# A change to a kernel

A Trainium2 kernel in raw Bass. Each change is traced through the code before it is run; then its result is given, and at the end why.

## The inputs

From the reference program:

~~~python
D_MODEL = 1024
BATCH = 1
SEQ = 256
DEPTH = 2
HEAD_DIM = 64
ROPE_THETA = 10000.0
EPS = 1e-6
F32 = jnp.float32
A_HEADS = 4
MOBA_BLOCK = 256
MOBA_TOPK = 3
MOBA_QCHUNK = 32
B_HEADS = 4
IDX_HEADS = 8
IDX_DIM = 64
DSA_TOPK_MAX = 256
DSA_QCHUNK = 64
C_HEADS = 4
C_VDIM = 2 * HEAD_DIM
DIFF_QCHUNK = 128
N_GROUPS = 4
EXPERTS_PER_GROUP = 8
N_EXPERTS = N_GROUPS * EXPERTS_PER_GROUP
EXPERT_TOPK = 2
D_EXPERT = 512
MOE_BLOCK = 256
A_W = A_HEADS * HEAD_DIM
B_W = B_HEADS * HEAD_DIM
C_QK_W = C_HEADS * HEAD_DIM
C_W = C_HEADS * C_VDIM
IN_SIZES = (A_W, A_W, A_W, B_W, B_W, B_W, IDX_HEADS * IDX_DIM, IDX_DIM, IDX_HEADS,
            C_QK_W, C_QK_W, C_QK_W, C_QK_W, C_W, D_MODEL, D_MODEL, D_MODEL)
D_IN = 3 * A_W + 3 * B_W + IDX_HEADS * IDX_DIM + IDX_DIM + IDX_HEADS + 4 * C_QK_W + C_W + 3 * D_MODEL
kernel_name = 'hybrid_moba_dsa_diffattn_hiermoe'
_drawn_inputs = setup_inputs
def setup_inputs(seed: int = 0) -> dict:
    key = jax.random.key(seed)
    ks = jax.random.split(key, 20)
    def nrm(k, shape, scale):
        return jax.random.normal(k, shape, F32) * scale
    return {
        'x': nrm(ks[0], (BATCH, SEQ, D_MODEL), 1.0),
        'norm_attn': 1.0 + nrm(ks[1], (DEPTH, D_MODEL), 0.02),
        'w_in': nrm(ks[2], (DEPTH, D_MODEL, D_IN), D_MODEL ** -0.5),
        'qk_gain': 1.0 + nrm(ks[3], (DEPTH, 6, HEAD_DIM), 0.02),
        'idx_k_gain': 1.0 + nrm(ks[4], (DEPTH, IDX_DIM), 0.02),
        'diff_lambda': nrm(ks[5], (DEPTH, 4, HEAD_DIM), 0.1),
        'diff_subln_gain': 1.0 + nrm(ks[6], (DEPTH, C_VDIM), 0.02),
        'w_proj_a': nrm(ks[7], (DEPTH, A_W, D_MODEL), A_W ** -0.5),
        'w_proj_b': nrm(ks[8], (DEPTH, B_W, D_MODEL), B_W ** -0.5),
        'w_proj_c': nrm(ks[9], (DEPTH, C_W, D_MODEL), C_W ** -0.5),
        'w_out': nrm(ks[10], (DEPTH, D_MODEL, D_MODEL), D_MODEL ** -0.5),
        'norm_ffn': 1.0 + nrm(ks[11], (DEPTH, D_MODEL), 0.02),
        'w_group': nrm(ks[12], (DEPTH, D_MODEL, N_GROUPS), D_MODEL ** -0.5),
        'b_group': nrm(ks[13], (DEPTH, N_GROUPS), 0.01),
        'w_router': nrm(ks[14], (DEPTH, D_MODEL, N_EXPERTS), D_MODEL ** -0.5),
        'b_router': nrm(ks[15], (DEPTH, N_EXPERTS), 0.01),
        'w_e_gate': nrm(ks[16], (DEPTH, N_EXPERTS, D_MODEL, D_EXPERT), D_MODEL ** -0.5),
        'w_e_up': nrm(ks[17], (DEPTH, N_EXPERTS, D_MODEL, D_EXPERT), D_MODEL ** -0.5),
        'w_e_down': nrm(ks[18], (DEPTH, N_EXPERTS, D_EXPERT, D_MODEL), D_EXPERT ** -0.5),
    }
def setup_inputs(seed=0):
    import zlib
    import numpy as np
    out = dict(_drawn_inputs(seed))
    spreads = {}
    factors = {'b_group': 8.101, 'b_router': 2.94}
    for name, (base, spread) in spreads.items():
        noise = np.random.default_rng([zlib.crc32(name.encode()), seed]).standard_normal(out[name].shape)
        drawn = base * np.exp(spread * noise) if base else spread * noise
        out[name] = jnp.asarray(drawn.astype(out[name].dtype))
    for name, factor in factors.items():
        out[name] = (out[name] * factor).astype(out[name].dtype)
    return out
~~~

## The kernel

This version passes the check below. Parts that the changes do not touch are left out, as marked.

~~~python
from contextlib import ExitStack
import concourse.bass as bass
from concourse import mybir
P = 128
T = 256
NT = T // P
D = 1024
KD = D // P
DEPTH = 2
HD = 64
EPS = 1e-6
SCALE = HD ** -0.5
NHEAD = 4
IDX_HEADS = 8
TOPK = min(256, T // 4)
CV = 2 * HD
NG = 4
EPG = 8
NE = NG * EPG
FE = 512
KF = FE // P
NR = NG + NE
D_IN = 6728
GATES = D_IN - 3 * D
RING = 10
W = 512
FULL = D_IN // W
TAIL = D_IN - FULL * W
QKV = GATES // W
MIX_RING = 2
MIX_SLABS = FULL + 1 + 4
QUARTERS = 4 * MIX_SLABS
QW = KD * W // 4
QBUFS = 4
LEAD = QBUFS - 1
BRANCH0 = 4 * (FULL + 1)
OUT0 = BRANCH0 + 8
PAIRS = NE // 2
PAIR_SLABS = 6
PASS_SLABS = PAIRS * PAIR_SLABS
BODY = 5
BODIES = PAIRS // BODY
REST = PAIRS - BODY * BODIES
ROUNDS = BODY * PAIR_SLABS // RING
PASS_LOADS = [len(range(k, PASS_SLABS, RING)) for k in range(RING)]
SLOTS = 64
NEG = -1e30
TAKEN = -3e38
QA, VA, QB, VB, QI, KI, WI, Q1, K1, VC = 0, 512, 768, 1280, 1536, 2048, 2112, 2120, 2632, 3144
GROUPS = [
# ... lines 51 to 57 left out
NGROUPS = len(GROUPS)
ROOTS = [0, 1, 3, 4]
NSUM = 33
NSETS = 8
T_QA, T_KA, T_QB, T_KB, T_QI, T_KI, T_Q1, T_Q2, T_K1, T_K2 = 0, 2, 4, 6, 8, 12, 0, 2, 4, 6
T_CHUNKS = 13
T_GROUP = [(0, 4), (4, 4), (8, 4), (12, 1), (0, 4), (4, 4)]
MAPS = [("idx", t, T_QI + 2 * g, None) for t in range(NT) for g in range(2)]
# ... lines 66 to 68 left out
NIDX = 4
SOFT = len(MAPS) - NIDX
UNIT_OF = {}
# ... lines 72 to 74 left out
UNITS = len(UNIT_OF)
V_OF = {"A": VA, "B": VB, "C2": VC}
O_OF = {"A": 0, "B": 256, "C2": 512}
def _order():
    steps = []
    def piece(*chunks):
        steps.extend(("quarter", 4 * s + 2 * half + i) for s, half in chunks for i in range(2))
    def step(*names):
        steps.extend(names)
# ... lines 84 to 120 left out
ORDER = _order()
def trunk(nc, x, norm_attn, w_in, qk_gain, idx_k_gain, diff_lambda, diff_subln_gain, w_proj_a,
          w_proj_b, w_proj_c, w_out, norm_ffn, w_group, b_group, w_router, b_router,
          w_e_gate, w_e_up, w_e_down, c_square, c_rope, c_causal, c_row, c_lam, out):
    F = mybir.dt.float32
    FR = mybir.dt.float32r
    I32 = mybir.dt.int32
    U32 = mybir.dt.uint32
    ALU = mybir.AluOpType
    ACT = mybir.ActivationFunctionType
    AX = mybir.AxisListType
    ctx = ExitStack()
    with ctx:
        def sb(name, shape, dt=F):
            return ctx.enter_context(nc.sbuf_tensor(name, shape, dt))
        def sem(name):
            return ctx.enter_context(nc.semaphore(name))
        ring = [sb(f"ring{k}", [P, KD * W]) for k in range(3)]
        ring.append(nc.alloc_sbuf_tensor_at("ring3", [P, KD * W], F, offset=nc.sbuf_base))
        o_hi = sb("o_hi", [P, KD, T], FR)
        o_lo = sb("o_lo", [P, KD, T], FR)
        w_hi = nc.alloc_sbuf_tensor_at("w_hi", [P, QBUFS, QW], FR, offset=nc.sbuf_base)
        ring.append(sb("ring4", [P, KD * W]))
        w_lo = nc.alloc_sbuf_tensor_at("w_lo", [P, QBUFS, QW], FR, offset=nc.sbuf_base)
        ring.append(sb("ring5", [P, KD * W]))
        ring.append(nc.alloc_sbuf_tensor_at("ring6", [P, KD * W], F, offset=nc.sbuf_base))
        h_hi = sb("h_hi", [P, KD, T], FR)
        h_lo = sb("h_lo", [P, KD, T], FR)
        QKV_LEFT = NT * GATES - KD * W
        GATES_LEFT = NT * 3 * D + T_CHUNKS * T - 2 * KD * W
        ring.append(nc.alloc_sbuf_tensor_at("ring7", [P, KD * W], F, offset=nc.sbuf_base + 4 * QKV_LEFT))
        ring.append(nc.alloc_sbuf_tensor_at("ring8", [P, KD * W], F, offset=nc.sbuf_base + 4 * (NT * GATES + KD * W + GATES_LEFT)))
        ring.append(nc.alloc_sbuf_tensor_at("ring9", [P, KD * W], F, offset=nc.sbuf_base + 4 * NT * GATES))
        qkv = sb("qkv", [P, NT, GATES])
        gates = sb("gates", [P, NT, 3 * D])
        m_hi = nc.alloc_sbuf_tensor_at("m_hi", [P, NT, KD, P], FR, offset=nc.sbuf_base)
        qkT = sb("qkT", [P, T_CHUNKS, T])
        xres = sb("xres", [P, NT, D])
        m_lo = nc.alloc_sbuf_tensor_at("m_lo", [P, NT, KD, P], FR, offset=nc.sbuf_base)
        xs = sb("xs", [P, NT, KD, P])
# ... lines 161 to 168 left out
        ident, tri, ones = square[:, 0, :], square[:, 1, :], square[:, 2, :]
# ... lines 170 to 172 left out
        iota64, limits = row[:, 0:64], row[:, 64:67]
# ... lines 174 to 221 left out
        chosen = sb("chosen", [P, NT, NE])
        rank = sb("rank", [P, NT, NE + 2])
        wt = sb("wt", [P, NT, NE + 2])
        count = sb("count", [P, NE])
        cmax = sb("cmax", [P, 1])
        over = sb("over", [P, 3])
        npf = sb("npf", [P, 1])
        npass = sb("npass", [P, 1], I32)
# ... lines 230 to 244 left out
        pick = one_hots[:, 0:256].rearrange("q (t s) -> q t s", t=NT)
        pickw = one_hots[:, 256:512].rearrange("q (t s) -> q t s", t=NT)
        pickwT = one_hots[:, 1024:1280].rearrange("q (t s) -> q t s", t=NT)
        bank = [ctx.enter_context(nc.psum_tensor(f"bank{b}", [P, 512], F)) for b in range(8)]
        x_in = sem("x_in")
# ... lines 250 to 258 left out
        NORMS = 2
# ... lines 260 to 262 left out
        xs_act = sem("xs_act")
        xs_dve = sem("xs_dve")
# ... lines 265 to 270 left out
        quarter_mm = sem("quarter_mm")
# ... lines 272 to 297 left out
        branch_used = sem("branch_used")
# ... lines 299 to 310 left out
        rank_mm = sem("rank_mm")
        routed = sem("routed")
        pick_ready = sem("pick_ready")
        gather_mm = sem("gather_mm")
        xgT_ready = sem("xgT_ready")
        silu_done = sem("silu_done")
        hid_ready = sem("hid_ready")
# ... lines 318 to 324 left out
        y_dve = sem("y_dve")
        combined = sem("combined")
        x_act = sem("x_act")
        x_dve = sem("x_dve")
        stored = sem("stored")
        past_wait = sem("past_wait")
        SMALLS = 8
        x_view = x.rearrange("b (t p) d -> p (b t) d", p=P)
        out_view = out.rearrange("b (t p) d -> p (b t) d", p=P)
        def counter(eng, tag):
            passes = eng.alloc_register(f"passes_{tag}")
            eng.reg_mov(passes, 0)
            return passes
        def count_of(eng, passes):
            return eng.snap(passes, min_val=0, max_val=4 * DEPTH)
        def wait_apart(eng, signal, value):
            eng.wait_ge(signal, value)
            eng.sem_inc(past_wait, 1)
        def loads_up_to(slot, n):
            return sum(3 if m in (FULL + 1, FULL + 2) else 1 for m in range(n + 1) if m % MIX_RING == slot)
        MIX_LOADS = [loads_up_to(slot, MIX_SLABS - 1) for slot in range(RING)]
        def slot_of(n):
            return n % MIX_RING
        HT_ORDER = ([(t, h) for h in range(2) for t in range(NT)], [(t, h) for t in range(NT) for h in range(2)])
        def chunked(tile):
            return tile.rearrange("q c p -> q p c")
        def place_free(eng, passes, b, n):
            eng.wait_ge(slab_credit, PASS_SLABS * passes + BODY * PAIR_SLABS * b + n + 1)
        def pass_begins(eng, passes, k):
            eng.wait_ge(slab_credit, PASS_SLABS * passes + k + 1 + RING * PASS_LOADS[k] - PASS_SLABS)
        def pair_slab(j, k):
            return (PAIR_SLABS * j + k) % RING, (PAIR_SLABS * j + k) // RING
        def wait_mix_slab(eng, n, L, p0):
            eng.wait_ge(slab_loaded[slot_of(n)],
                        16 * (MIX_LOADS[slot_of(n)] * L + PASS_LOADS[slot_of(n)] * p0 + loads_up_to(slot_of(n), n)))
        EARLY = {11: 2}
        def score_bank(m):
            return 6 if m in (1, 3) else 2
        block = ctx.enter_context(nc.Block())
        @block.sync
        def _(sp):
            sp.dma_start(xres[:, :, :], x_view).then_inc(x_in, 16)
            passes = counter(sp, "sp")
            with sp.Fori(0, DEPTH) as L:
                p0 = count_of(sp, passes)
                def load_expert(pair, j, k):
                    w = (w_e_gate, w_e_up, w_e_down)[k // 2]
                    slot = pair_slab(j, k)[0]
                    sp.dma_start(ring[slot][:, :], w[L, 2 * pair + k % 2, :, :].rearrange("(p c) n -> p (c n)", p=P)).then_inc(slab_loaded[slot], 16)
# ... lines 374 to 388 left out
                for n in range(1, MIX_SLABS):
# ... lines 390 to 418 left out
                    else:
                        h = n - FULL - 3
                        sp.dma_start(ring[k][:, :].rearrange("q (c n) -> q c n", c=4),
                                     w_out[L, D // 2 * h:D // 2 * h + D // 2, :].rearrange("(c p) n -> p c n", p=P)).then_inc(slab_loaded[k], 16)
                def load_pairs(passes, b, count, first=0):
                    for n in range(first, count * PAIR_SLABS):
                        place_free(sp, passes, b, n)
                        load_expert(BODY * b + n // PAIR_SLABS, n // PAIR_SLABS, n % PAIR_SLABS)
                def load_pass(passes):
                    load_pairs(passes, 0, BODY, RING)
                    with sp.Fori(1, BODIES) as b:
                        load_pairs(passes, b, BODY)
                    load_pairs(passes, BODIES, REST)
                for slot, signal, value in ((3, quarter_mm, QUARTERS * L + OUT0),
                                            (0, lo_done, QUARTERS * L + OUT0 + 4),
                                            (9, branch_used, 6 * (L + 1)),
                                            (1, lo_done, QUARTERS * (L + 1)),
                                            (4, quarter_mm, QUARTERS * (L + 1)),
                                            (5, quarter_mm, QUARTERS * (L + 1)),
                                            (8, quarter_mm, QUARTERS * (L + 1))):
                    wait_apart(sp, signal, value)
                    load_expert(slot // PAIR_SLABS, slot // PAIR_SLABS, slot % PAIR_SLABS)
                load_pass(p0)
                wait_apart(sp, routed, L + 1)
                n = sp.value_load(npass[0:1, 0:1], min_val=1, max_val=4)
                with sp.If(n > 1):
# ... lines 445 to 447 left out
                            load_expert(k // PAIR_SLABS, k // PAIR_SLABS, k % PAIR_SLABS)
                        load_pass(p0 + more)
                sp.reg_add(passes, passes, n)
            sp.wait_ge(x_act, DEPTH + 1)
            sp.wait_ge(x_dve, DEPTH + 1)
            sp.dma_start(out_view, xres[:, :, :]).then_inc(stored, 16)
            sp.wait_ge(stored, 16)
        @block.tensor
        def _(pe):
            pe.sem_inc(slab_credit, RING)
            pe.wait_ge(square_in, 16)
            passes = counter(pe, "pe")
            with pe.Fori(0, DEPTH) as L:
                p0 = count_of(pe, passes)
                def transpose_x(n):
                    for t, h in HT_ORDER[n]:
                            if h == 0 and n == 0:
                                pe.wait_ge((xs_act, xs_dve)[t], L + 1)
                            elif h == 0:
                                pe.wait_ge(xs_mixed, NT * L + t + 1)
                            for c in range(4):
                                mm = nc.tensor.transpose(bank[4 + 2 * t + h][:, P * c:P * c + P], xs[:, t, 4 * h + c, :], ident)
                            mm.then_inc(hT_mm, 1)
                transpose_x(0)
                def parts(out, n, lhs_hi, lhs_lo, col, w, start, stop):
                    hi, lo = w_hi[:, n % QBUFS, col:col + w], w_lo[:, n % QBUFS, col:col + w]
                    nc.tensor.matmul(out, lhs_hi, hi, start=start, stop=False)
                    nc.tensor.matmul(out, lhs_hi, lo, start=False, stop=False)
                    return nc.tensor.matmul(out, lhs_lo, hi, start=False, stop=stop)
                def quarter(n):
                    s, qc = n // 4, n % 4
                    w = W if s < FULL else TAIL
                    pe.wait_ge(lo_done, QUARTERS * L + n + 1)
                    for t in range(NT):
                        if n == 0 and t == 0:
                            pe.wait_ge(x_act, L + 1)
                        if n in (0, 2):
                            pe.wait_ge(hT_ready, 4 * NORMS * L + n + t + 1)
                        if qc == 0:
                            pe.wait_ge(in_evac, NT * ((FULL + 1) * L + s) + t + 1)
                        for c in range(2):
                            k = 2 * qc + c
                            mm = parts(bank[t][:, 0:w], n, h_hi[:, k, P * t:P * t + P], h_lo[:, k, P * t:P * t + P],
                                       w * c, w, k == 0, k == KD - 1)
                        if t == 0 and qc == 3:
                            mm.then_inc(in_mm, 1)
                    mm.then_inc(quarter_mm, 1)
                def heads():
                    for t in range(NT):
                        pe.wait_ge(heads_ready, NT * L + t + 1)
                        for h in range(2):
                            for j in range(4):
                                mm = nc.tensor.transpose(bank[4 + 2 * t + h][:, P * j:P * j + P], xs[:, t, 4 * h + j, :], ident)
                            mm.then_inc(oT_mm, 1)
                turned = [0]
                def turn(g):
                    pe.wait_ge(rotated, NGROUPS * L + g + 1)
                    k0, nk = T_GROUP[g]
                    if turned[0]:
                        pe.wait_ge(qkT_act, (NGROUPS * NT) * L + turned[0])
                    for t in range(NT):
                        for j in range(nk):
                            col = GROUPS[g][0] + P * j
                            src = ki2[:, t, :] if g == 3 else qkv[:, t, col:col + P]
                            mm = nc.tensor.transpose(bank[4 + t][:, P * j:P * j + P], src, ident)
                        mm.then_inc(qkT_mm, 1)
                    turned[0] += NT
# ... lines 515 to 531 left out
                def probs(m):
                    kind, t, _, _ = MAPS[m]
                    u = UNIT_OF[m]
                    src = sprob[(m - 1) % 2 if kind == "C2" else m % 2]
                    if kind == "C2":
                        pe.wait_ge(prob_ready, 2 * L + t + 1)
                    else:
                        pe.wait_ge(exp_done, SOFT * L + m - NIDX + 1)
                    for b in range(t + 1):
                        for h in range(NHEAD):
                            mm = nc.tensor.transpose(bank[4 + b][:, P * h:P * h + P], src[h][:, P * b:P * b + P], ident)
                        mm.then_inc(probT_mm, 1)
# ... lines 544 to 585 left out
                def turn_merged(h):
                    pe.wait_ge(branch_used, 6 * L + 3 * h + 3)
                    for t in range(NT):
                        for j in range(4):
                            mm = nc.tensor.transpose(bank[(6, 0)[h] + t][:, P * j:P * j + P],
                                                     merged[:, t, W * h + P * j:W * h + P * j + P], ident)
                        mm.then_inc(mT_mm, 1)
                def out_quarter(n):
                    k = n - OUT0
                    pe.wait_ge(lo_done, QUARTERS * L + n + 1)
                    if k % 4 == 0:
                        pe.wait_ge(mT_lo, 4 * L + k // 2 + 2)
                    for t in range(NT):
                        for h in range(2):
                            mm = parts(bank[4 + 2 * t + h][:, :], n, m_hi[:, t, k, :], m_lo[:, t, k, :], W * h, W, k == 0, k == KD - 1)
                        if t == 0 and k == KD - 1:
                            mm.then_inc(out_mm, 1)
                    mm.then_inc(quarter_mm, 1)
# ... lines 604 to 637 left out
                def pair_steps(ps, b, j, pairs):
                        def loaded(k):
                            slot, times = pair_slab(j, k)
                            pe.wait_ge(slab_loaded[slot], 16 * (MIX_LOADS[slot] * (L + 1) + PASS_LOADS[slot] * (p0 + ps) + ROUNDS * b + times + 1))
                        def slab(k):
                            return ring[pair_slab(j, k)[0]]
                        pe.wait_ge(pick_ready, L + (p0 + ps) * (PAIRS + 1) + BODY * b + j + 1)
                        for c in range(KD):
                            for t in range(NT):
# ... lines 647 to 658 left out
                                                          slab(2 * m + e)[:, W * c:W * c + W], start=c == 0, stop=c == KD - 1)
                                    if c == KD - 1:
                                        mm.then_inc(slab_credit, 1)
                        for t in range(NT):
                            mm = nc.tensor.transpose(bank[6][:, P * t:P * t + P], pickw[:, t, :], ident)
                        mm.then_inc(pickwT_mm, 1)
                        pe.wait_ge(hid_ready, pairs + 1)
# ... lines 666 to 685 left out
                        for h in range(2):
                            pe.wait_ge((y_act, y_dve)[h], pairs + 1)
                            for t in range(NT):
                                mm = nc.tensor.matmul(bank[2 * t + h][:, :], pickwT[:, t, :], ysb[:, W * h:W * h + W],
                                                      start=False, stop=True, skip_group_check=True)
                        mm.then_inc(combined, 1)
                with pe.Fori(0, n_pass) as ps:
                    with pe.Fori(0, BODIES) as b:
# ... lines 694 to 699 left out
        def _(act):
# ... lines 701 to 703 left out
            act.dma_start(causal[:, :, :], c_causal).then_inc(consts_in, 16)
            act.dma_start(row[:, :], c_row).then_inc(consts_in, 16)
            act.dma_start(lamc[:, :, :], c_lam).then_inc(consts_in, 16)
            act.wait_ge(x_dve, 1)
            act.wait_ge(x_in, 16)
            passes = counter(act, "act")
            def root_table():
                nc.scalar.activation(unread[:, :], eps[:, :], ACT.Sqrt)
            nc.scalar.activation(chunked(xs[:, 0, :, :]), xres[:, 0, :].rearrange("q (p c) -> q p c", c=KD), ACT.Copy).then_inc(xs_act, 1)
            act.sem_inc(x_act, 1)
            with act.Fori(0, DEPTH) as L:
                p0 = count_of(act, passes)
                def roots_of_squares(n, scratch):
                    for t in range(NT):
                        nc.scalar.activation(scratch, xres[:, t, :], ACT.Square, accum_out=ssq[:, t:t + 1]).then_inc(squared, 1)
                        act.wait_ge(squared, NT * (NORMS * L + n) + t + 1)
                    nc.scalar.activation(rt[:, :], ssq[:, :], ACT.Sqrt, bias=eps[:, 0:1], scale=1.0 / D).then_inc(rooted, 1)
                def split_hi(n):
                    wait_mix_slab(act, n // 4, L, p0)
                    if n >= QBUFS:
                        act.wait_ge(quarter_mm, QUARTERS * L + n - QBUFS + 1)
                    w = QW if n // 4 != FULL else 2 * TAIL
                    nc.scalar.activation(w_hi[:, n % QBUFS, 0:w], ring[slot_of(n // 4)][:, w * (n % 4):w * (n % 4) + w], ACT.Copy).then_inc(hi_done, 1)
                split_hi(0)
                act.wait_ge(x_act, L + 1)
                act.wait_ge(x_dve, L + 1)
                roots_of_squares(0, qkv_flat[:, 0:D])
                for n in range(1, LEAD):
                    split_hi(n)
                def quarter(n):
                    if n % 4 == 3:
                        chunk_out(n // 4, 0)
                        chunk_out(n // 4, 1)
                    if n + LEAD < QUARTERS:
                        split_hi(n + LEAD)
                def chunk_out(s, t):
                    w = W if s < FULL else TAIL
                    if t == 0:
                        act.wait_ge(in_mm, (FULL + 1) * L + s + 1)
                    else:
                        act.wait_ge(quarter_mm, QUARTERS * L + 4 * s + 4)
                    if (s, t) == (0, 0):
                        act.wait_ge(rstd_ready, NORMS * L + 1)
                    src = bank[t]
                    if (s, t) == (11, 0):
                        wait_apart(act, rotated, NGROUPS * (L + 1))
                    if s < QKV:
                        nc.scalar.activation(qkv[:, t, W * s:W * s + w], src[:, 0:w], ACT.Copy, scale=rstd[:, t:t + 1]).then_inc(in_evac, 1)
                    elif s == QKV:
                        v = GATES - QKV * W
                        nc.scalar.activation(qkv[:, t, W * s:GATES], src[:, 0:v], ACT.Copy, scale=rstd[:, t:t + 1])
                        nc.scalar.activation(gates[:, t, 0:W - v], src[:, v:W], ACT.Tanh, scale=half_rstd[:, t:t + 1]).then_inc(in_evac, 1)
                    else:
                        nc.scalar.activation(gates[:, t, W * s - GATES:W * s - GATES + w], src[:, 0:w], ACT.Tanh, scale=half_rstd[:, t:t + 1]).then_inc(in_evac, 1)
                def roots(g):
                    _, sets, per, _, h0, _ = GROUPS[g]
                    nh = sets * per if g < 4 else NSUM - h0
                    act.wait_ge(sums_ready, len(ROOTS) * L + ROOTS.index(g) + 1)
                    nc.scalar.activation(hrt[:, :, h0:h0 + nh], hss[:, :, h0:h0 + nh], ACT.Sqrt,
                                         bias=eps[:, 0:1], scale=1.0 / HD).then_inc(roots_ready, 1)
                turned = [0]
                def turn(g):
                    k0, nk = T_GROUP[g]
                    for t in range(NT):
                        turned[0] += 1
                        act.wait_ge(qkT_mm, NGROUPS * NT * L + turned[0])
                        nc.scalar.activation(qkT[:, k0:k0 + nk, P * t:P * t + P],
                                             bank[4 + t][:, 0:P * nk].rearrange("q (j s) -> q j s", j=nk), ACT.Copy).then_inc(qkT_act, 1)
# ... lines 772 to 790 left out
                def probs(m):
                    u = UNIT_OF[m]
                    act.wait_ge(probT_mm, 9 * L + (3 * u) // 2 + 1)
                    nc.scalar.activation(probT[u][:, 0, :, :].rearrange("q h t -> q (h t)"), bank[4][:, :], ACT.Copy).then_inc(probT_act, 1)
                def values(m):
                    kind, t, _, _ = MAPS[m]
                    if (kind, t) == ("C2", NT - 1):
                        act.wait_ge(oss_ready, NT * (L + 1))
                        nc.scalar.activation(ort[:, :, :], oss[:, :, :], ACT.Sqrt, bias=eps[:, 0:1], scale=1.0 / CV).then_inc(ort_ready, 1)
                def out_hi(signal_in, value, dst, src, scale, signal_out):
                    act.wait_ge(signal_in, value)
                    nc.scalar.activation(dst, src[:, :].rearrange("q (j s) -> q j s", j=4), ACT.Copy, scale=scale).then_inc(signal_out, 1)
                def heads():
                    for t in range(NT):
                        for h in range(2):
                            out_hi(oT_mm, 4 * L + 2 * t + h + 1, o_hi[:, 4 * h:4 * h + 4, P * t:P * t + P], bank[4 + 2 * t + h], 1.0, oT_hi)
                def exp_lambda():
                    act.wait_ge(ldot_ready, L + 1)
                    nc.scalar.activation(lexp[:, :], ldot[:, :], ACT.Exp).then_inc(lexp_ready, 1)
# ... lines 810 to 833 left out
                nc.scalar.activation(eexp[:, :], edif[:, :], ACT.Exp).then_inc(eexp_ready, 1)
                wait_apart(act, routed, L + 1)
                n_pass = act.value_load(npass[0:1, 0:1], min_val=1, max_val=4)
                with act.Fori(0, n_pass) as ps:
                    with act.Fori(0, PAIRS) as i:
# ... lines 839 to 841 left out
                        act.wait_ge(pickwT_mm, pairs + 1)
                        nc.scalar.activation(pickwT.rearrange("q t s -> q (t s)"), bank[6][:, 0:T], ACT.Copy).then_inc(pickwT_ready, 1)
                        act.wait_ge(hidT_mm, 2 * pairs + 1)
                        nc.scalar.activation(hidT[:, 0:2, :].rearrange("q c s -> q (c s)"), bank[4][:, 0:2 * P], ACT.Copy).then_inc(hidT_act, 1)
                        act.wait_ge(down_mm, pairs + 1)
                        nc.scalar.activation(ysb[:, 0:W], bank[7][:, :], ACT.Copy).then_inc(y_act, 1)
                root_table()
                act.wait_ge(combined, (p0 + n_pass) * PAIRS)
                for h in range(2):
                    last = nc.scalar.activation(chunked(xs[:, 0, :, P // 2 * h:P // 2 * h + P // 2]),
                                                bank[h][:, :].rearrange("q (p c) -> q p c", c=KD), ACT.Copy)
                last.then_inc(xs_act, 1)
                for h in range(2):
                    last = nc.scalar.activation(xres[:, 0, W * h:W * h + W], bank[h][:, :], ACT.Copy)
                last.then_inc(x_act, 1)
                act.reg_add(passes, passes, n_pass)
        @block.gpsimd
        def _(pool):
            with pool.Fori(0, DEPTH) as L:
                for n in range(QUARTERS):
                    pool.wait_ge(hi_done, QUARTERS * L + n + 1)
                    w = QW if n // 4 != FULL else 2 * TAIL
                    nc.gpsimd.tensor_tensor(w_lo[:, n % QBUFS, 0:w], ring[slot_of(n // 4)][:, w * (n % 4):w * (n % 4) + w],
                                            w_hi[:, n % QBUFS, 0:w].bitcast(F), ALU.subtract).then_inc(lo_done, 1)
        @block.vector
        def _(dve):
# ... lines 868 to 872 left out
            v.memset(rank[:, :, :], -1.0)
            v.memset(wt[:, :, :], 0.0)
            dve.drain()
            dve.sem_inc(x_dve, 1)
            dve.wait_ge(x_in, 16)
            v.tensor_copy(chunked(xs[:, 1, :, :]), xres[:, 1, :].rearrange("q (p c) -> q p c", c=KD)).then_inc(xs_dve, 1)
            passes = counter(dve, "dve")
            with dve.Fori(0, DEPTH) as L:
                p0 = count_of(dve, passes)
                def norm(n, gain):
                    if n == 0:
                        dve.wait_ge(first_gain_in, 16 * (L + 1))
                    else:
                        dve.wait_ge(gain_in, 16 * (L + 1))
                    for i, (t, h) in enumerate(HT_ORDER[n]):
                            dve.wait_ge(hT_mm, 4 * (NORMS * L + n) + i + 1)
                            src = bank[4 + 2 * t + h][:, :].rearrange("q (c s) -> q c s", c=4)
                            dst = (h_hi, hnT)[n][:, 4 * h:4 * h + 4, P * t:P * t + P]
                            last = v.tensor_tensor(dst, src, gain[:, 4 * h:4 * h + 4].unsqueeze(2).broadcast_to([P, 4, P]), ALU.mult)
                            if n == 0:
                                dve.drain()
                                for c in range(4):
                                    k = 4 * h + c
                                    last = v.scalar_tensor_tensor(out=h_lo[:, k, P * t:P * t + P], in0=src[:, c, :], scalar=gain[:, k:k + 1],
                                                                  in1=h_hi[:, k, P * t:P * t + P].bitcast(F), op0=ALU.mult, op1=ALU.subtract)
                            last.then_inc(hT_ready, 1)
                    dve.wait_ge(rooted, NORMS * L + n + 1)
                    v.reciprocal(rstd[:, :], rt[:, :])
                    dve.drain()
                    v.tensor_scalar(half_rstd[:, :], rstd[:, :], 0.5, None, ALU.mult).then_inc(rstd_ready, 1)
                norm(0, g_attn)
                dve.wait_ge(consts_in, 64)
                dve.wait_ge(smalls_in, 16 * SMALLS * (L + 1))
                H = HD // 2
# ... lines 907 to 918 left out
                def sum_squares(g):
                    col, sets, per, _, h0, _ = GROUPS[g]
                    nh = sets * per
                    w = HD * nh
                    for t in range(NT):
                        v.tensor_tensor(xs_flat[:, t, W:W + w], qkv[:, t, col:col + w], qkv[:, t, col:col + w], ALU.mult)
                    dve.drain()
                    for t in range(NT):
                        v.tensor_reduce(hss[:, t, h0:h0 + nh], xs_flat[:, t, W:W + w].rearrange("q (h d) -> q h d", h=nh), AX.X, ALU.add)
                    dve.drain()
# ... lines 929 to 1007 left out
                def probabilities_out(m):
                    u = UNIT_OF[m]
                    if MAPS[m][1] == 1:
                        dve.wait_ge(probT_mm, 9 * L + (3 * (u + 1)) // 2)
                        v.tensor_copy(probT[u][:, 1, :, :].rearrange("q h t -> q (h t)"), bank[5][:, :]).then_inc(probT_dve, 1)
# ... lines 1013 to 1079 left out
                def out_lo(signal_in, value, dst, hi, src, scale, signal_out):
                    dve.wait_ge(signal_in, value)
                    v.scalar_tensor_tensor(out=dst, in0=src[:, :].rearrange("q (j s) -> q j s", j=4), scalar=scale, in1=hi.bitcast(F),
                                           op0=ALU.mult, op1=ALU.subtract).then_inc(signal_out, 1)
# ... lines 1084 to 1145 left out
                for t in range(NT):
                    v.max_index(ei8[:, t, :], e8[:, t, :], elm[:, t, :])
                v.tensor_tensor(edif[:, :], e8[:, :, 1], e8[:, :, 0], ALU.subtract).then_inc(edif_ready, 1)
                dve.drain()
                v.tensor_copy(eif[:, :, :], ei8[:, :, 0:2])
# ... lines 1151 to 1153 left out
                                    eif[:, :, k:k + 1].broadcast_to([P, NT, NE]), ALU.is_equal)
                dve.drain()
                v.tensor_tensor(chosen[:, :, :], oh1[:, :, :], oh2[:, :, :], ALU.add).then_inc(chosen_ready, 1)
                dve.wait_ge(gexp_ready, L + 1)
                v.tensor_reduce(gsum[:, :], gexp[:, :, :], AX.X, ALU.add)
                dve.wait_ge(eexp_ready, L + 1)
                v.tensor_scalar(edif[:, :], eexp[:, :], 1.0, None, ALU.add)
# ... lines 1161 to 1168 left out
                    v.tensor_tensor(oh[:, :, :], oh[:, :, :], ew[:, :, k:k + 1].broadcast_to([P, NT, NE]), ALU.mult)
                dve.drain()
                v.tensor_tensor(wt[:, :, 0:NE], oh1[:, :, :], oh2[:, :, :], ALU.add)
                dve.wait_ge(rank_mm, L + 1)
                v.tensor_scalar(rank[:, :, 0:NE], bank[5][:, 0:NT * NE].rearrange("q (t e) -> q t e", t=NT), 1.0, None, ALU.add)
                v.tensor_reduce(count[:, :], bank[5][:, 2 * NE:4 * NE].rearrange("q (t e) -> q e t", t=NT), AX.X, ALU.add)
                dve.drain()
                v.tensor_reduce(cmax[:, :], count[:, :], AX.X, ALU.max)
                v.tensor_tensor(rank[:, :, 0:NE], rank[:, :, 0:NE], chosen[:, :, :], ALU.mult)
                dve.drain()
                v.tensor_tensor(over[:, :], limits, cmax[:, 0:1].broadcast_to([P, 3]), ALU.is_lt)
                v.tensor_scalar(rank[:, :, 0:NE], rank[:, :, 0:NE], 1.0, None, ALU.subtract)
                dve.drain()
                v.tensor_reduce(npf[:, :], over[:, :], AX.X, ALU.add)
                dve.drain()
                v.tensor_scalar(npass[:, :], npf[:, :], 1.0, None, ALU.add).then_inc(routed, 1)
                def one_hot(e):
                    shape = [P, NT, 2, SLOTS]
                    v.tensor_tensor(pick.rearrange("q t (e s) -> q t e s", e=2), iota64.unsqueeze(1).unsqueeze(1).broadcast_to(shape),
                                    rank[:, :, bass.ds(e, 2)].unsqueeze(3).broadcast_to(shape), ALU.is_equal)
                    dve.drain()
                    v.tensor_tensor(pickw.rearrange("q t (e s) -> q t e s", e=2), pick.rearrange("q t (e s) -> q t e s", e=2),
                                    wt[:, :, bass.ds(e, 2)].unsqueeze(3).broadcast_to(shape), ALU.mult).then_inc(pick_ready, 1)
                one_hot(0)
                wait_apart(dve, routed, L + 1)
                dve.sem_inc(smalls_free, 1)
                n_pass = dve.value_load(npass[0:1, 0:1], min_val=1, max_val=4)
                with dve.Fori(0, n_pass) as ps:
                    with dve.Fori(0, PAIRS) as i:
                        pairs = dve.snap((p0 + ps) * PAIRS + i)
                        for h in range(2):
                            dve.wait_ge(gather_mm, 2 * pairs + h + 1)
                            v.tensor_tensor(xgT[:, 4 * h:4 * h + 4, :], bank[6 + h][:, :].rearrange("q (c s) -> q c s", c=4),
                                            g_ffn[:, 4 * h:4 * h + 4].unsqueeze(2).broadcast_to([P, 4, P]), ALU.mult).then_inc(xgT_ready, 1)
                        dve.wait_ge(slab_credit, PAIR_SLABS * pairs + RING + 4)
                        dve.wait_ge(silu_done, pairs + 1)
# ... lines 1205 to 1214 left out
                    dve.drain()
                    one_hot(0)
                dve.sem_inc(gain_free, 1)
                dve.wait_ge(combined, (p0 + n_pass) * PAIRS)
                for h in range(2):
                    last = v.tensor_copy(chunked(xs[:, 1, :, P // 2 * h:P // 2 * h + P // 2]),
                                         bank[2 + h][:, :].rearrange("q (p c) -> q p c", c=KD))
                last.then_inc(xs_dve, 1)
                for h in range(2):
                    v.tensor_copy(xres[:, 1, W * h:W * h + W], bank[2 + h][:, :])
                dve.drain()
                dve.sem_inc(x_dve, 1)
                dve.reg_add(passes, passes, n_pass)
_INS = ["x", "norm_attn", "w_in", "qk_gain", "idx_k_gain", "diff_lambda", "diff_subln_gain", "w_proj_a",
        "w_proj_b", "w_proj_c", "w_out", "norm_ffn", "w_group", "b_group", "w_router", "b_router",
# ... lines 1230 to 1249 left out
def kernel(**inputs):
# ... lines 1251 to 1260 left out
    for name, a in arrays.items():
        args.append(nc.dram_tensor(name, a.shape, _mybir.dt.from_np(a.dtype), kind="ExternalInput").ap())
    args.append(nc.dram_tensor("out", (1, T, D), _mybir.dt.float32, kind="ExternalOutput").ap())
# ... lines 1264 to 1267 left out
~~~

## The check

Each version is built for the chip and then run in the instruction-level simulator with its race detector on. The run must end, and the outputs must be finite and agree with the reference within bounds. A version can fail by a data race, a semaphore race, a deadlock, NaN or inf, wrong values, a read of memory that it has not written, or a refusal by the build. The simulator fills memory that was never written with NaN and refuses most reads of bytes that still belong to an earlier tile. The race detector takes semaphore waits and drains, with what follows from them, as order. Queue order serves between TensorE's matmuls and transposes, except in the row-tile case below; on another engine it does not order a compute instruction's write after an earlier compute instruction's read, whatever the distance. It also counts as data races, when nothing orders them, two engines on one PSUM bank and 32-partition quadrant, reads included; two matmuls from different row tiles of one tiling mode into one bank and quadrant; and two Pool instructions in which different Q7 cores both read or both write the same 16 partitions, the cores being counted from each operand's start partition. A wait on an engine's compute instruction covers its earlier compute instructions. Most reads of SBUF or PSUM bytes last written under another tensor's name are refused, padding included.

## Change 1, to the kernel above

~~~diff
--- before.py
+++ after.py
@@ -140,17 +140,18 @@
         o_hi = sb("o_hi", [P, KD, T], FR)
         o_lo = sb("o_lo", [P, KD, T], FR)
         w_hi = nc.alloc_sbuf_tensor_at("w_hi", [P, QBUFS, QW], FR, offset=nc.sbuf_base)
-        ring.append(sb("ring4", [P, KD * W]))
+        slot8 = sb("ring8", [P, KD * W])
         w_lo = nc.alloc_sbuf_tensor_at("w_lo", [P, QBUFS, QW], FR, offset=nc.sbuf_base)
-        ring.append(sb("ring5", [P, KD * W]))
-        ring.append(nc.alloc_sbuf_tensor_at("ring6", [P, KD * W], F, offset=nc.sbuf_base))
+        slot9 = sb("ring9", [P, KD * W])
+        slot6 = nc.alloc_sbuf_tensor_at("ring6", [P, KD * W], F, offset=nc.sbuf_base)
         h_hi = sb("h_hi", [P, KD, T], FR)
         h_lo = sb("h_lo", [P, KD, T], FR)
         QKV_LEFT = NT * GATES - KD * W
         GATES_LEFT = NT * 3 * D + T_CHUNKS * T - 2 * KD * W
-        ring.append(nc.alloc_sbuf_tensor_at("ring7", [P, KD * W], F, offset=nc.sbuf_base + 4 * QKV_LEFT))
-        ring.append(nc.alloc_sbuf_tensor_at("ring8", [P, KD * W], F, offset=nc.sbuf_base + 4 * (NT * GATES + KD * W + GATES_LEFT)))
-        ring.append(nc.alloc_sbuf_tensor_at("ring9", [P, KD * W], F, offset=nc.sbuf_base + 4 * NT * GATES))
+        slot7 = nc.alloc_sbuf_tensor_at("ring7", [P, KD * W], F, offset=nc.sbuf_base + 4 * QKV_LEFT)
+        slot4 = nc.alloc_sbuf_tensor_at("ring4", [P, KD * W], F, offset=nc.sbuf_base + 4 * (NT * GATES + KD * W + GATES_LEFT))
+        slot5 = nc.alloc_sbuf_tensor_at("ring5", [P, KD * W], F, offset=nc.sbuf_base + 4 * NT * GATES)
+        ring += [slot4, slot5, slot6, slot7, slot8, slot9]
         qkv = sb("qkv", [P, NT, GATES])
         gates = sb("gates", [P, NT, 3 * D])
         m_hi = nc.alloc_sbuf_tensor_at("m_hi", [P, NT, KD, P], FR, offset=nc.sbuf_base)
@@ -311,6 +312,7 @@
         rank_mm = sem("rank_mm")
         routed = sem("routed")
         pick_ready = sem("pick_ready")
+        pickw_ready = sem("pickw_ready")
         gather_mm = sem("gather_mm")
         xgT_ready = sem("xgT_ready")
         silu_done = sem("silu_done")
@@ -325,7 +327,7 @@
         y_dve = sem("y_dve")
         combined = sem("combined")
         x_act = sem("x_act")
-        x_dve = sem("x_dve")
+        eps_set = sem("eps_set")
         stored = sem("stored")
         past_wait = sem("past_wait")
         SMALLS = 8
@@ -431,11 +433,11 @@
                     load_pairs(passes, BODIES, REST)
                 for slot, signal, value in ((3, quarter_mm, QUARTERS * L + OUT0),
                                             (0, lo_done, QUARTERS * L + OUT0 + 4),
-                                            (9, branch_used, 6 * (L + 1)),
+                                            (5, branch_used, 6 * (L + 1)),
                                             (1, lo_done, QUARTERS * (L + 1)),
                                             (4, quarter_mm, QUARTERS * (L + 1)),
-                                            (5, quarter_mm, QUARTERS * (L + 1)),
-                                            (8, quarter_mm, QUARTERS * (L + 1))):
+                                            (8, quarter_mm, QUARTERS * (L + 1)),
+                                            (9, quarter_mm, QUARTERS * (L + 1))):
                     wait_apart(sp, signal, value)
                     load_expert(slot // PAIR_SLABS, slot // PAIR_SLABS, slot % PAIR_SLABS)
                 load_pass(p0)
@@ -448,8 +450,7 @@
                             load_expert(k // PAIR_SLABS, k // PAIR_SLABS, k % PAIR_SLABS)
                         load_pass(p0 + more)
                 sp.reg_add(passes, passes, n)
-            sp.wait_ge(x_act, DEPTH + 1)
-            sp.wait_ge(x_dve, DEPTH + 1)
+            sp.wait_ge(x_act, NT * DEPTH + 1)
             sp.dma_start(out_view, xres[:, :, :]).then_inc(stored, 16)
             sp.wait_ge(stored, 16)
         @block.tensor
@@ -457,6 +458,11 @@
             pe.sem_inc(slab_credit, RING)
             pe.wait_ge(square_in, 16)
             passes = counter(pe, "pe")
+            pe.wait_ge(x_in, 16)
+            for t in range(NT):
+                for h in range(2):
+                    mm = nc.tensor.matmul(bank[2 * t + h][:, :], ident, xres[:, t, W * h:W * h + W], start=True, stop=True)
+            mm.then_inc(combined, 1)
             with pe.Fori(0, DEPTH) as L:
                 p0 = count_of(pe, passes)
                 def transpose_x(n):
@@ -480,7 +486,7 @@
                     pe.wait_ge(lo_done, QUARTERS * L + n + 1)
                     for t in range(NT):
                         if n == 0 and t == 0:
-                            pe.wait_ge(x_act, L + 1)
+                            pe.wait_ge(x_act, NT * L + 1)
                         if n in (0, 2):
                             pe.wait_ge(hT_ready, 4 * NORMS * L + n + t + 1)
                         if qc == 0:
@@ -659,6 +665,7 @@
                                                           slab(2 * m + e)[:, W * c:W * c + W], start=c == 0, stop=c == KD - 1)
                                     if c == KD - 1:
                                         mm.then_inc(slab_credit, 1)
+                        pe.wait_ge(pickw_ready, L + (p0 + ps) * (PAIRS + 1) + BODY * b + j + 1)
                         for t in range(NT):
                             mm = nc.tensor.transpose(bank[6][:, P * t:P * t + P], pickw[:, t, :], ident)
                         mm.then_inc(pickwT_mm, 1)
@@ -704,13 +711,14 @@
             act.dma_start(causal[:, :, :], c_causal).then_inc(consts_in, 16)
             act.dma_start(row[:, :], c_row).then_inc(consts_in, 16)
             act.dma_start(lamc[:, :, :], c_lam).then_inc(consts_in, 16)
-            act.wait_ge(x_dve, 1)
-            act.wait_ge(x_in, 16)
+            act.wait_ge(eps_set, 1)
             passes = counter(act, "act")
             def root_table():
                 nc.scalar.activation(unread[:, :], eps[:, :], ACT.Sqrt)
-            nc.scalar.activation(chunked(xs[:, 0, :, :]), xres[:, 0, :].rearrange("q (p c) -> q p c", c=KD), ACT.Copy).then_inc(xs_act, 1)
-            act.sem_inc(x_act, 1)
+            def x_out(t):
+                for h in range(2):
+                    last = nc.scalar.activation(xres[:, t, W * h:W * h + W], bank[2 * t + h][:, :], ACT.Copy)
+                last.then_inc(x_act, 1)
             with act.Fori(0, DEPTH) as L:
                 p0 = count_of(act, passes)
                 def roots_of_squares(n, scratch):
@@ -724,12 +732,20 @@
                         act.wait_ge(quarter_mm, QUARTERS * L + n - QBUFS + 1)
                     w = QW if n // 4 != FULL else 2 * TAIL
                     nc.scalar.activation(w_hi[:, n % QBUFS, 0:w], ring[slot_of(n // 4)][:, w * (n % 4):w * (n % 4) + w], ACT.Copy).then_inc(hi_done, 1)
-                split_hi(0)
-                act.wait_ge(x_act, L + 1)
-                act.wait_ge(x_dve, L + 1)
+                pass_begins(act, p0, 8)
+                pass_begins(act, p0, 9)
+                for n in range(LEAD):
+                    split_hi(n)
+                act.wait_ge(combined, p0 * PAIRS + 1)
+                for h in range(2):
+                    last = nc.scalar.activation(chunked(xs[:, 0, :, P // 2 * h:P // 2 * h + P // 2]),
+                                                bank[h][:, :].rearrange("q (p c) -> q p c", c=KD), ACT.Copy)
+                last.then_inc(xs_act, 1)
+                x_out(0)
+                act.wait_ge(xs_dve, L + 1)
+                x_out(1)
+                act.wait_ge(x_act, NT * (L + 1))
                 roots_of_squares(0, qkv_flat[:, 0:D])
-                for n in range(1, LEAD):
-                    split_hi(n)
                 def quarter(n):
                     if n % 4 == 3:
                         chunk_out(n // 4, 0)
@@ -845,16 +861,10 @@
                         nc.scalar.activation(hidT[:, 0:2, :].rearrange("q c s -> q (c s)"), bank[4][:, 0:2 * P], ACT.Copy).then_inc(hidT_act, 1)
                         act.wait_ge(down_mm, pairs + 1)
                         nc.scalar.activation(ysb[:, 0:W], bank[7][:, :], ACT.Copy).then_inc(y_act, 1)
-                root_table()
-                act.wait_ge(combined, (p0 + n_pass) * PAIRS)
-                for h in range(2):
-                    last = nc.scalar.activation(chunked(xs[:, 0, :, P // 2 * h:P // 2 * h + P // 2]),
-                                                bank[h][:, :].rearrange("q (p c) -> q p c", c=KD), ACT.Copy)
-                last.then_inc(xs_act, 1)
-                for h in range(2):
-                    last = nc.scalar.activation(xres[:, 0, W * h:W * h + W], bank[h][:, :], ACT.Copy)
-                last.then_inc(x_act, 1)
                 act.reg_add(passes, passes, n_pass)
+            act.wait_ge(combined, count_of(act, passes) * PAIRS + 1)
+            for t in range(NT):
+                x_out(t)
         @block.gpsimd
         def _(pool):
             with pool.Fori(0, DEPTH) as L:
@@ -873,9 +883,7 @@
             v.memset(rank[:, :, :], -1.0)
             v.memset(wt[:, :, :], 0.0)
             dve.drain()
-            dve.sem_inc(x_dve, 1)
-            dve.wait_ge(x_in, 16)
-            v.tensor_copy(chunked(xs[:, 1, :, :]), xres[:, 1, :].rearrange("q (p c) -> q p c", c=KD)).then_inc(xs_dve, 1)
+            dve.sem_inc(eps_set, 1)
             passes = counter(dve, "dve")
             with dve.Fori(0, DEPTH) as L:
                 p0 = count_of(dve, passes)
@@ -900,6 +908,11 @@
                     v.reciprocal(rstd[:, :], rt[:, :])
                     dve.drain()
                     v.tensor_scalar(half_rstd[:, :], rstd[:, :], 0.5, None, ALU.mult).then_inc(rstd_ready, 1)
+                dve.wait_ge(combined, p0 * PAIRS + 1)
+                for h in range(2):
+                    last = v.tensor_copy(chunked(xs[:, 1, :, P // 2 * h:P // 2 * h + P // 2]),
+                                         bank[2 + h][:, :].rearrange("q (p c) -> q p c", c=KD))
+                last.then_inc(xs_dve, 1)
                 norm(0, g_attn)
                 dve.wait_ge(consts_in, 64)
                 dve.wait_ge(smalls_in, 16 * SMALLS * (L + 1))
@@ -1154,6 +1167,32 @@
                                     eif[:, :, k:k + 1].broadcast_to([P, NT, NE]), ALU.is_equal)
                 dve.drain()
                 v.tensor_tensor(chosen[:, :, :], oh1[:, :, :], oh2[:, :, :], ALU.add).then_inc(chosen_ready, 1)
+                dve.wait_ge(rank_mm, L + 1)
+                v.tensor_scalar(rank[:, :, 0:NE], bank[5][:, 0:NT * NE].rearrange("q (t e) -> q t e", t=NT), 1.0, None, ALU.add)
+                v.tensor_reduce(count[:, :], bank[5][:, 2 * NE:4 * NE].rearrange("q (t e) -> q e t", t=NT), AX.X, ALU.add)
+                dve.drain()
+                v.tensor_reduce(cmax[:, :], count[:, :], AX.X, ALU.max)
+                v.tensor_tensor(rank[:, :, 0:NE], rank[:, :, 0:NE], chosen[:, :, :], ALU.mult)
+                dve.drain()
+                v.tensor_tensor(over[:, :], limits, cmax[:, 0:1].broadcast_to([P, 3]), ALU.is_lt)
+                v.tensor_scalar(rank[:, :, 0:NE], rank[:, :, 0:NE], 1.0, None, ALU.subtract)
+                dve.drain()
+                v.tensor_reduce(npf[:, :], over[:, :], AX.X, ALU.add)
+                dve.drain()
+                v.tensor_scalar(npass[:, :], npf[:, :], 1.0, None, ALU.add).then_inc(routed, 1)
+                def slots_of(e):
+                    shape = [P, NT, 2, SLOTS]
+                    v.tensor_tensor(pick.rearrange("q t (e s) -> q t e s", e=2), iota64.unsqueeze(1).unsqueeze(1).broadcast_to(shape),
+                                    rank[:, :, bass.ds(e, 2)].unsqueeze(3).broadcast_to(shape), ALU.is_equal).then_inc(pick_ready, 1)
+                    dve.drain()
+                def weighted_slots(e):
+                    shape = [P, NT, 2, SLOTS]
+                    v.tensor_tensor(pickw.rearrange("q t (e s) -> q t e s", e=2), pick.rearrange("q t (e s) -> q t e s", e=2),
+                                    wt[:, :, bass.ds(e, 2)].unsqueeze(3).broadcast_to(shape), ALU.mult).then_inc(pickw_ready, 1)
+                def one_hot(e):
+                    slots_of(e)
+                    weighted_slots(e)
+                slots_of(0)
                 dve.wait_ge(gexp_ready, L + 1)
                 v.tensor_reduce(gsum[:, :], gexp[:, :, :], AX.X, ALU.add)
                 dve.wait_ge(eexp_ready, L + 1)
@@ -1169,27 +1208,8 @@
                     v.tensor_tensor(oh[:, :, :], oh[:, :, :], ew[:, :, k:k + 1].broadcast_to([P, NT, NE]), ALU.mult)
                 dve.drain()
                 v.tensor_tensor(wt[:, :, 0:NE], oh1[:, :, :], oh2[:, :, :], ALU.add)
-                dve.wait_ge(rank_mm, L + 1)
-                v.tensor_scalar(rank[:, :, 0:NE], bank[5][:, 0:NT * NE].rearrange("q (t e) -> q t e", t=NT), 1.0, None, ALU.add)
-                v.tensor_reduce(count[:, :], bank[5][:, 2 * NE:4 * NE].rearrange("q (t e) -> q e t", t=NT), AX.X, ALU.add)
-                dve.drain()
-                v.tensor_reduce(cmax[:, :], count[:, :], AX.X, ALU.max)
-                v.tensor_tensor(rank[:, :, 0:NE], rank[:, :, 0:NE], chosen[:, :, :], ALU.mult)
-                dve.drain()
-                v.tensor_tensor(over[:, :], limits, cmax[:, 0:1].broadcast_to([P, 3]), ALU.is_lt)
-                v.tensor_scalar(rank[:, :, 0:NE], rank[:, :, 0:NE], 1.0, None, ALU.subtract)
-                dve.drain()
-                v.tensor_reduce(npf[:, :], over[:, :], AX.X, ALU.add)
-                dve.drain()
-                v.tensor_scalar(npass[:, :], npf[:, :], 1.0, None, ALU.add).then_inc(routed, 1)
-                def one_hot(e):
-                    shape = [P, NT, 2, SLOTS]
-                    v.tensor_tensor(pick.rearrange("q t (e s) -> q t e s", e=2), iota64.unsqueeze(1).unsqueeze(1).broadcast_to(shape),
-                                    rank[:, :, bass.ds(e, 2)].unsqueeze(3).broadcast_to(shape), ALU.is_equal)
-                    dve.drain()
-                    v.tensor_tensor(pickw.rearrange("q t (e s) -> q t e s", e=2), pick.rearrange("q t (e s) -> q t e s", e=2),
-                                    wt[:, :, bass.ds(e, 2)].unsqueeze(3).broadcast_to(shape), ALU.mult).then_inc(pick_ready, 1)
-                one_hot(0)
+                dve.drain()
+                weighted_slots(0)
                 wait_apart(dve, routed, L + 1)
                 dve.sem_inc(smalls_free, 1)
                 n_pass = dve.value_load(npass[0:1, 0:1], min_val=1, max_val=4)
@@ -1215,15 +1235,6 @@
                     dve.drain()
                     one_hot(0)
                 dve.sem_inc(gain_free, 1)
-                dve.wait_ge(combined, (p0 + n_pass) * PAIRS)
-                for h in range(2):
-                    last = v.tensor_copy(chunked(xs[:, 1, :, P // 2 * h:P // 2 * h + P // 2]),
-                                         bank[2 + h][:, :].rearrange("q (p c) -> q p c", c=KD))
-                last.then_inc(xs_dve, 1)
-                for h in range(2):
-                    v.tensor_copy(xres[:, 1, W * h:W * h + W], bank[2 + h][:, :])
-                dve.drain()
-                dve.sem_inc(x_dve, 1)
                 dve.reg_add(passes, passes, n_pass)
 _INS = ["x", "norm_attn", "w_in", "qk_gain", "idx_k_gain", "diff_lambda", "diff_subln_gain", "w_proj_a",
         "w_proj_b", "w_proj_c", "w_out", "norm_ffn", "w_group", "b_group", "w_router", "b_router",
~~~

### Trace

1. The diff, hunk by hunk.
 - Allocation: the bytes over w_hi become ring8, those over w_lo ring9; the two tensors over `gates`/`qkT` become ring4 and ring5. ring6 and ring7 keep their bytes.
 - Semaphores: `pickw_ready` is added, `x_dve` goes, `eps_set` comes.
 - Sync: early-load list renumbered (5, 1, 4, 8, 9); the final wait becomes `x_act >= NT * DEPTH + 1`.
 - Tensor, start: four identity matmuls of `xres` into banks 0 to 3, `combined` +1. `quarter` waits `x_act >= NT * L + 1`. `pickw_ready` is waited on before the pickw transposes.
 - Scalar: `x_out(t)` added; the layer starts with two `pass_begins`, three `split_hi`, a `combined` wait, xs and xres copies; the layer-end copies go; a final pair of `x_out` follows the loop.
 - Vector: the xs copy of half 1 moves to the layer start; rank work and `slots_of(0)` move before the weights; the layer-end copies go.

2. Ring bytes. `ring` holds 0 to 3 before `ring += [slot4, ... slot9]`, so indices and names match. w_hi is QBUFS*QW = 4*1024 = 4096 words, equal to KD*W. Slots 8 and 9 now load at `quarter_mm >= QUARTERS * (L + 1)`, when the last matmul on w_hi and w_lo has completed. Slot 5 takes the bytes and the `branch_used` wait of the former slot 9; slot 4 takes those of the former slot 8. Each load uses pair slot//6 and k slot%6, so contents follow the index.

3. Does the earlier `split_hi` overwrite ring8 while experts are still reading it? PASS_LOADS[8] is len(range(8,96,10)) = 9, and PASS_LOADS[9] is also 9. `pass_begins(act, p0, 8)` waits for 96*p0 + 9 + 90 - 96 = 96*p0 + 3; for slot 9 it is 96*p0 + 4. At layer 0 these are 3 and 4, below the initial credit 10. With p0 = 1 they are 99 and 100. Slab 88, last in slot 8, brings the credit to 10 + 89 = 99; slab 89 brings it to 100. Both waits stand before the first write of w_hi, and the Pool write of w_lo follows `hi_done`. The overlap is ordered.

4. New ring4 and ring5 hold slabs 94 and 95, which are read in the last pair. The next writers of those bytes are gates and qkT. Scalar's `act.wait_ge(combined, p0 * PAIRS + 1)` covers all pair matmuls of the previous layer before any `chunk_out` or `turn`. The scratch `qkv_flat[:, 0:D]` ends at word 1024, below ring7's start at 2*3656 - 4096 = 3216.

5. Initial matmuls. `pe.wait_ge(square_in, 16)` covers ident and `pe.wait_ge(x_in, 16)` covers xres. Each output is 512 fp32 columns, one bank, with start=True. One increment on the last serves as completion, since the Trainium skill states that matmuls complete in program order. `combined` is then 1 + 16 per pass: 1 at layer 0, 17 at layer 1 with one pass, 33 at the end. The waits `p0 * PAIRS + 1` give exactly those values.

6. Bank sharing at layer start. Scalar copies banks 0 and 1 while Vector copies banks 2 and 3. Scalar reaches banks 2 and 3 only after `act.wait_ge(xs_dve, L + 1)`, which Vector's second copy increments. No two engines meet on a bank. The half-slices hold 64*8 = 512 elements, the same (p c) order as before.

7. `x_act` counts. `x_out(t)` adds 1 per call, on its second copy. Layer 0 reaches 1, 2; layer 1 reaches 3, 4; the calls after the loop reach 5, 6. `act.sem_inc(x_act, 1)` at the start is removed. The old total was 1 + DEPTH = 3, exactly the old wait, so the printed account leaves no other increment. Tensor's `x_act >= NT * L + 1` is 1 and 3: x_out(0) has finished with banks 0 and 1, which are the only banks `quarter` writes. `roots_of_squares` waits 2 and 4, both halves. Those two fit.

8. Is the final Sync wait enough for both halves? `sp.wait_ge(x_act, NT * DEPTH + 1)` is 2*2 + 1 = 5. The value 5 comes from the final `x_out(0)`; the final `x_out(1)` raises it to 6. After 5, `sp.dma_start(out_view, xres[:, :, :])` reads both halves, including `xres[:, 1, :]`. At that point Scalar's copies of banks 2 and 3 into `xres[:, 1, 0:512]` and `xres[:, 1, 512:1024]` follow the increment that released the DMA.

9. Could another relation order the DMA after x_out(1)? Sync's last waits before this one are `routed` and slab credits, all earlier. The old `sp.wait_ge(x_dve, DEPTH + 1)`, which covered half 1, is removed, and half 1 has moved to Scalar. The removed wait has no replacement: reaching 5 says nothing about instructions later in the Scalar queue. The DMA read of xres half 1 and the Scalar write of it are unordered. The finding stands on every schedule, since the graph itself lacks the edge.

10. Could an earlier fault come first? pick and pickw: per layer one `slots_of(0)` and one `weighted_slots(0)`, and per pass 16 `one_hot` calls in the loop (partly left out) plus one more. Both counters thus match `L + (p0 + ps) * (PAIRS + 1) + BODY * b + j + 1`: 1 for the first pair, 16 for the last pair, 19 for layer 1's first pair after one pass.

11. The moved rank block: `rank_mm` waits on work after `chosen_ready`, which stands above. `rank` is drained after the subtract (twice) before `slots_of` reads it. `slots_of` ends in a drain and `weighted_slots(0)` is preceded by a new one, so wt and pick are settled. In-place writes of oh1 and oh2 come after those drains, so the earlier reads for `chosen` are ordered.

12. Removed waits at the layer end: Vector's and Scalar's `combined` waits reappear at the next layer start. Vector's read of banks 2 and 3 at the end of the last layer is no longer needed. `eps_set` replaces `x_dve >= 1` for the memsets, after a drain. The x_in wait dropped from both engines is carried by `combined >= 1`. Scalar's write of xres half 1 follows `xs_dve`, so earlier Vector uses of it are covered; later Vector uses follow `rooted`.

13. Deadlock: Scalar's next-layer start needs PE progress and mix slab 0. PE's pair 15 needs `y_act`, already issued by Scalar, so no cycle appears in the printed lines. Lines within `pair_steps` and `finish` are left out and not judged.

14. Weighing: the layer-start accesses close by their counts. The output DMA waits for 5 of 6 increments and reads half 1 of xres while Scalar may still write it. Values in that half may also be stale, but the race detector would report the unordered accesses first. The forecast is a data race at the final store.

Verdict before the run: it fails with a data race (chance of passing: 4 in 100).

### Result

The version failed with a data race.

~~~text
RaceCondition: Single-core race (core 0)
READ(xres) without proper synchronization with prior op WRITE(xres) which is Activation instruction #522, but this READ is only synchronized with Activation instructions through #521. The current op is SDMA packets on HWDGE queue of SP (qSPDynamicHW) engines 0,1,2,3,4,5,6,7,8,9,10,11,12,13,14,15 (#257 on engine 0).
Prior Instruction I-4281 : ACT Activation out=[dt.float32@xres_set+1024:[[2048, 128], [1, 512]]] in=[dt.float32@bank2_set:[[512, 128], [1, 512]], 0, 1, 0] func=ActivationFunctionType.Copy 
Current Instruction I-1088 :  SP DMACopy wait:S[x_act]>=5 out=[dt.float32@out_set:[[1024, 128], [131072, 2], [1, 1024]]] in=[dt.float32@xres_set:[[2048, 128], [1024, 2], [1, 1024]]] queue=qSPDynamicHW mode=Copy oob_is_err=True cce_op=AluOpType.bypass single_packet=False ant_dge_precooked=True  update:S[stored]+=16
~~~

## Trying a fix

Steps 8 and 9 of the trace found this fault. The message's `S[x_act]>=5` is Sync's final wait; Activation #521 is the last copy of `x_out(0)`, and #522, reading bank2 and writing `xres` at +1024, is the first copy of `x_out(1)`. The wait has to count 6, that is NT * (DEPTH + 1).

~~~diff
--- before.py
+++ after.py
@@ -451,5 +451,5 @@
                         load_pass(p0 + more)
                 sp.reg_add(passes, passes, n)
-            sp.wait_ge(x_act, NT * DEPTH + 1)
+            sp.wait_ge(x_act, NT * (DEPTH + 1))
             sp.dma_start(out_view, xres[:, :, :]).then_inc(stored, 16)
             sp.wait_ge(stored, 16)
~~~

`x_out` adds one per call: two calls in each of two layers and two after the loop make 6, so the new wait is reachable and covers both copies of half 1. No buffer or semaphore is added. The message names the output DMA at the end of the kernel, so most accesses before it have been checked; a fault elsewhere in the reordered work or wrong values could still have been hidden. Chance of passing: 88 in 100.

The patched version passed the check.

The run confirms that waiting for all 6 increments closes the race, and that no hidden second fault shows under this check; the patched version was not run on a chip. The patch cures the fault: it supplies the missing order and adds none beyond what the store needs, since the store reads both halves. It gives up no part of the change, and the printed lines show no other place to mend.

## Why change 1 failed

The deciding rule is that a wait for at least a count covers only the work up to the increment that reaches it; it comes from the code's counts, and the run bears it out. Before the change, half 1 was covered by `sp.wait_ge(x_dve, DEPTH + 1)`, after a drain on Vector. A chip would be exposed too: the Trainium skill says, in its architecture overview, that engines are independent and meet only through semaphores, so the store can read old values of half 1 (not run).

The trace in hindsight. Steps 8 and 9 decided it, and they hold: the wait stops one increment short, and no other wait in Sync covers half 1. Steps 7, 10 and 13 lean partly on left-out lines, as they say or imply. The patched version, which differs only in the wait's value, settles under this check the doubts about the ring renumbering, the moved rank block and a deadlock; it settles nothing for the chip.

To carry over. When a copy moves to another engine and its semaphore is dropped, recount the total of the surviving semaphore through the calls after the loop, and check that each wait left on it reaches the last increment that its reader needs, without passing the total.
